# A change to a kernel

A Trainium2 kernel in raw Bass. Each change is traced through the code before it is run; then its result is given, and at the end why.

## The inputs

From the reference program:

~~~python
D_MODEL = 1024
BATCH = 1
SEQ = 256
DEPTH = 1
CHUNK = 64
N_MEM = 256
EPS = 1e-6
NEG_INF = -1e30
N_NORMS = 6
BRANCH_DIM = D_MODEL // 2
N_BRANCH = 3
HEAD_DIM = 64
A_Q_HEADS = BRANCH_DIM // HEAD_DIM
A_KV_HEADS = 2
A_GROUP = A_Q_HEADS // A_KV_HEADS
A_Q_DIM = A_Q_HEADS * HEAD_DIM
A_KV_DIM = A_KV_HEADS * HEAD_DIM
WINDOW = 128
WINDOW_CHUNKS = WINDOW // CHUNK
ATT_BLOCK = 128
SGU_CHUNK = 128
SGU_GROUPS = 4
SGU_DIM = BRANCH_DIM
SGU_GROUP_DIM = SGU_DIM // SGU_GROUPS
POOL_WINDOWS = (2, 4, 8, 16)
POOL_GROUPS = 4
POOL_DIM = BRANCH_DIM
POOL_GROUP_DIM = POOL_DIM // POOL_GROUPS
IN_SIZES = (A_Q_DIM, A_KV_DIM, A_KV_DIM, SGU_DIM, SGU_DIM, POOL_DIM, N_BRANCH * D_MODEL)
IN_DIM = A_Q_DIM + 2 * A_KV_DIM + 2 * SGU_DIM + POOL_DIM + N_BRANCH * D_MODEL
MEM_HEADS = 4
MEM_HEAD_DIM = 128
MEM_DIM = MEM_HEADS * MEM_HEAD_DIM
D_FF = 4 * D_MODEL
DEPTH_2 = 2
N_A = DEPTH_2 // 2
N_B = DEPTH_2 - N_A
N_HEADS = D_MODEL // HEAD_DIM
N_META = 16
BLOCK = 128
CONV_WIDTH = 3
def setup_inputs(seed=0):
    out = dict(first_inputs(seed))
    for name, value in second_inputs(seed + 1).items():
        if name != "x":
            out[name + "_2"] = value
    return out
def setup_inputs(seed=0):
    import zlib
    import numpy as np
    out = dict(_drawn_inputs(seed))
    spreads = {}
    factors = {'attn_sinks': 8.0,
     'norm_mix_g_2': 5.196,
     'norm_ffn_g_2': 4.959,
     'ffn_conv_b_2': 8.0,
     'rw_w1_2': 8.0,
     'rw_w2_2': 8.0,
     'rw_a0_2': 4.356,
     'rw_a1_2': 4.645,
     'rw_a2_2': 4.725,
     'rw_lnx_g_2': 64.0,
     'rw_lnx_b_2': 64.0,
     'kv_norm_g_2': 26.658,
     'final_norm_g_2': 8.082}
    for name, (base, spread) in spreads.items():
        noise = np.random.default_rng([zlib.crc32(name.encode()), seed]).standard_normal(out[name].shape)
        drawn = base * np.exp(spread * noise) if base else spread * noise
        out[name] = __import__('jax').numpy.asarray(drawn.astype(out[name].dtype))
    for name, factor in factors.items():
        out[name] = (out[name] * factor).astype(out[name].dtype)
    return out
~~~

## The kernel

This version passes the check below. Parts that the changes do not touch are left out, as marked.

~~~python
from contextlib import ExitStack
from dataclasses import dataclass
import numpy as np
import concourse.bass as bass
from concourse import mybir
ALU = mybir.AluOpType
ACT = mybir.ActivationFunctionType
F32 = mybir.dt.float32
AX_X = mybir.AxisListType.X
P = 128
D = 1024
KT = D // P
S = 256
META = 16
L = S + META
RING = 8
BLK = 8 * P
EPS = 1e-6
GN_EPS = 64e-5
NEG = -1e30
GB = 4
# ... lines 22 to 32 left out
FIRST = {}
_n = 0
for _name, _count in STREAM:
    FIRST[_name] = _n
# ... lines 37 to 46 left out
N_COLS = _n
CH = 64
LEVELS = (2, 4, 8, 16, 32)
NC = 5
def shape_constants():
# ... lines 52 to 54 left out
    parts = {
# ... lines 56 to 64 left out
        "pairs0": (h // 2 == t // 2) & (h > t) & (h < META),
        "ident64": h == t,
        "scan": np.tile(((np.arange(L) != 0) & (np.arange(L) % CH != META)).astype(np.float32), (P, 1)),
    }
    c2 = np.arange(2 * P)[None, :]
# ... lines 70 to 75 stand in the diff
    back[:16] = heads.transpose(2, 1, 0)
    parts["from_head"] = back.reshape(P, KT * P)
    parts["strict_neg"] = np.where(r < c, 0.0, NEG)
    parts["meta_rows"] = np.repeat(h < META, 8, axis=1)
    t = np.arange(16) + 1
    parts["inv_cnt"] = np.tile(np.concatenate([1.0 / np.minimum(t, w) for w in (2, 4, 8, 16)]), (P, 1))
    at, n = {}, 0
    for k, v in parts.items():
        at[k] = (n, n + v.shape[1])
        n += v.shape[1]
    return np.concatenate([np.asarray(v, np.float32) for v in parts.values()], axis=1), at
CONSTS, CONST_AT = shape_constants()
class Chain:
    def __init__(self, eng, sem):
        self.eng, self.sem, self.n, self.loop = eng, sem, 0, None
    def __call__(self, ins):
        ins.then_inc(self.sem, 1)
# ... lines 93 to 99 left out
class Marks:
    def __init__(self, sem, names):
        self.sem, self.names, self.next = sem, names.split(), 0
    def reach(self, ins, name):
        assert self.names[self.next % len(self.names)] == name, (self.names[self.next], name)
        self.next += 1
        ins.then_inc(self.sem, 1)
    def wait(self, eng, name, it=None):
        n = self.names.index(name) + 1
        eng.wait_ge(self.sem, n if it is None else it * len(self.names) + n)
class Steps:
    def __init__(self, sem, steps):
        self.sem, self.at, n = sem, {}, 0
        for step in steps.split():
            name, count = step.split(":")
            self.at[name], n = n, n + int(count)
    def wait(self, eng, name, n=1):
        eng.wait_ge(self.sem, self.at[name] + n)
# ... lines 118 to 146 left out
        self.t, self.width, self.at = tensor, width, 0
    def take(self, *dims):
        n = int(np.prod(dims))
        a = self.t[:, self.at:self.at + n]
        self.at += n
        assert self.at <= self.width, (self.at, self.width)
        if len(dims) == 2:
            return a.rearrange("p (a b) -> p a b", a=dims[0])
        if len(dims) == 4:
            return a.rearrange("p (a b c d) -> p a b c d", a=dims[0], b=dims[1], c=dims[2])
        if len(dims) == 3:
            return a.rearrange("p (a b c) -> p a b c", a=dims[0], b=dims[1])
        return a
def program(nc, stream, x_t, mem_t, meta_t, cols_d, consts_d, sinks_d, ws_t, b_sp, w_pool,
            w1_d, a1_d, g1_d, w2_d, a2_d, g2_d, out_t):
    with ExitStack() as ctx:
        def sem(name):
            return ctx.enter_context(nc.semaphore(name))
        ring = ctx.enter_context(nc.sbuf_tensor("ring", [P, RING, BLK], F32))
        consts = ctx.enter_context(nc.sbuf_tensor("consts", [P, CONSTS.shape[1]], F32))
        cols = ctx.enter_context(nc.sbuf_tensor("cols", [P, N_COLS], F32))
        res = ctx.enter_context(nc.sbuf_tensor("res", [P, KT, L], F32))
        small = ctx.enter_context(nc.sbuf_tensor("small", [P, 64], F32))
        rs = ctx.enter_context(nc.sbuf_tensor("rs", [P, L], F32))
        width = (212863 // 4) - (RING * BLK + CONSTS.shape[1] + N_COLS + KT * L + 64 + L) - 16
        width -= width % 8
        arena = ctx.enter_context(nc.sbuf_tensor("arena", [P, width], F32))
        ps = ctx.enter_context(nc.psum_tensor("ps", [P, 8, 512], F32))
        def const(name, rows=P):
            a, b = CONST_AT[name]
            return consts[0:rows, a:b]
        def col(name, k, rows=P):
            return cols[0:rows, COLS[name] + k:COLS[name] + k + 1]
        def col_wide(name, k, n, t):
            a = COLS[name] + k
            return cols[:, a:a + n].unsqueeze(2).to_broadcast([P, n, t])
        def over(a, n):
            return a.unsqueeze(1).to_broadcast([P, n, a.shape[1]])
        ident = const("ident")
# ... lines 186 to 203 left out
        lora_at = one.at
# ... lines 205 to 236 left out
        used = sem("blocks_used")
# ... lines 238 to 241 left out
        ev = {}
# ... lines 243 to 286 left out
        def product_at(y, i, p, more=1):
            bank, at = y.place[p]
# ... lines 289 to 294 left out
        def arrived(eng, b, it=None):
            v = 16 * (b // RING + 1)
            eng.wait_ge(landed[b % RING], v if it is None else it * 16 + v)
        two = Space(arena, width)
        ar = two.take(2, KT, L)
        bk = two.take(2, KT, L)
        kkn, r_y = ar[:, 0], ar[:, 1]
        bb, k2 = bk[:, 0], bk[:, 1]
        vv, gg = two.take(KT, L), two.take(KT, L)
        lw_at = two.at
        lw = two.take(KT, L)
        s16a, s16b = two.take(L), two.take(L)
        chunk_at = two.at
# ... lines 308 to 314 stand in the diff
        g2s, g2t = two.take(D), two.take(D)
# ... lines 316 to 321 stand in the diff
        epre, ep = lw, xm[0]
        two.at = lora_at + KT * (64 + 64 + 160) + 4 * D + 4 * KT * L
        en = two.take(KT, L)
        dec = two.take(KT, NC)
        two.at = chunk_at
        gram = [two.take(KT, 2, 2 * CH) for _ in range(NC)]
# ... lines 328 to 333 left out
        two.at = lw_at
# ... lines 335 to 345 left out
        at = KT * L * 3 + 4 * L + F2 * L
# ... lines 347 to 354 left out
        at = KT * L * 7 + 4 * L + F2 * L
# ... lines 356 to 360 left out
        at = three.at
# ... lines 362 to 391 left out
        assert four.at <= KT * L * 2 + 4 * L + F2 * L
        ZC = [0, L, L + L - P]
        for name in ("upq", "rw_r", "rw_k", "rw_v", "lora", "exp_kk", "exp_rk", "rw_o", "ffa_up", "ffa_down",
# ... lines 395 to 405 stand in the diff
            return t0, META if c == 0 else CH
        def levels_of(c):
            return LEVELS[:3] if c == 0 else LEVELS
# ... lines 409 to 411 left out
        u_ready, t_added = [sem(f"inv_u{i}") for i in range(2)], [sem(f"inv_added{i}") for i in range(2)]
        def past(c, more):
            return sum(len(levels_of(d)) + more for d in range(c % 2, c, 2))
# ... lines 415 to 419 left out
        o_ready, o_copied = sem("chunk_out"), sem("chunk_out_copied")
# ... lines 421 to 429 left out
        def take_wait(eng):
            eng.sem_inc(passed, 1)
        def gps(n, w=L):
            return ps[:, n, 0:w]
        def second_sync(sp):
            for i in range(4):
                sp.wait_ge(final, i + 1)
# ... lines 437 to 442 stand in the diff
                if k_mix > 1:
                    pe.wait_ge(mixed, k_mix)
                for k in range(KT):
                    if k_mix == 1 and k % 2 == 0:
                        pe.wait_ge(mix_part, k // 2 + 1)
                    last = mm(ps[0:m1 - m0, bank, 0:L], w[:, k, m0:m1], buf[:, k, :], k == 0, k == KT - 1)
# ... lines 449 to 451 left out
            lora_in(xm[1], a1s, 0, 64, 5, "a1", 2)
            pe.wait_ge(rooted, 9)
            lora_in(xm[2], g1s, 0, P, 6, None, 3)
            lora_in(xm[2], g1s, P, 160, 7, "g1", 3)
            pe.sem_inc(ev["rw_r"], GB)
            pe.sem_inc(ev["rw_k"], GB)
# ... lines 458 to 522 stand in the diff
                mm(gps(bank), const("mean"), sqb[:, 0, :], True, False)
                pe.wait_ge(res_sq, 8 * i + 8)
                mm(gps(bank), const("mean"), sqb[:, 7, :], False, True).then_inc(summed, 1)
            def ffn(name, i, before):
                up, down = name + "_up", name + "_down"
                pe.sem_inc(ev[up], GB)
# ... lines 529 to 574 left out
        def seven_products(pe, mm, name, second=None, only=None):
# ... lines 576 to 580 left out
            for i in y.pairs() if only is None else (only,):
# ... lines 582 to 585 left out
                for g, n in enumerate(y.groups):
                    b, done = y.block(i, g), 4 * y.group(i, g)
# ... lines 588 to 595 left out
                    for p in ORDER:
                        if p in (6, 7, 3):
                            pe.wait_ge(w_summed, done + {6: 2, 7: 3, 3: 4}[p])
                        bank = y.place[p][0]
# ... lines 600 to 612 left out
        def weight_sums(dve, tt, name, i, g):
            y = SEVEN[name]
            b, done = y.block(i, g), 4 * y.group(i, g)
# ... lines 616 to 629 left out
        def x_sums(link, tt, name, at=slice(None)):
# ... lines 631 to 636 left out
        def seven_vector(dve, tt, name, quads, then=None):
# ... lines 638 to 647 left out
        def chunk_tensor(pe, mm):
# ... lines 649 to 664 left out
            def slope(c):
                bank = 2 * (c % 2)
# ... lines 667 to 752 left out
            def answer(c):
# ... lines 754 to 759 left out
                for q in range(KT):
                    for p in range(2):
                        last = mm(ps[HALF[p], 5, q * CH:q * CH + w], uv[c % 2][:, q, p, :],
                                  gram[c][:, q, p, CH:CH + w], True, c == 0)
                    if c:
                        for p in range(2):
                            r = HALF[p]
# ... lines 767 to 772 stand in the diff
            grams(1)
            flip(0)
# ... lines 775 to 839 left out
            solve(3)
            grow_y(4, 32)
# ... lines 842 to 852 stand in the diff
            with eng.Fori(0, 2) as it:
                turn(2, it)
# ... lines 855 to 857 left out
        def unit(eng, s, u, it):
            if u >= 0:
                eng.wait_ge(s, u + 1 if it is None else it * 2 + (u + 1))
# ... lines 861 to 902 left out
        def load_lora(act):
            for dst, src in ((w1s, w1_d), (a1s, a1_d), (g1s, g1_d), (w2s[0:64, :], w2_d), (a2s[0:64, :], a2_d),
                             (g2s, g2_d[0:P, :]), (g2t[0:32, :], g2_d[P:160, :])):
                act.dma_start(dst, src).then_inc(ld_l, 16)
        def second_scalar(act, link, f, root, squares_of_res):
            cp = nc.scalar.copy
            squares_of_res(xm[0], res, res_up, 0)
            root(6, L, which=9)
            pe2.wait(act, "w1")
            act2m.reach(f(tw[0:64, :], ps[0:64, 4, 0:L], ACT.Tanh), "tw")
            pe2.wait(act, "a1")
# ... lines 914 to 948 stand in the diff
            root(7, L, which=11)
            for name in ("sb_k", "sb_v", "sb_q"):
# ... lines 951 to 957 left out
        def residual_scalar(act, f, name, gain, seven):
            for j in range(KT):
# ... lines 960 to 962 left out
                f(sqb[:, j, :], res[:, j, :], ACT.Square).then_inc(res_sq, 1)
                f(hf[:, j, :], res[:, j, :], ACT.Copy, scale=col(gain[0], gain[1] + j)).then_inc(res_scaled, 1)
        def ffn_scalar(act, f, root, name, layer, which):
# ... lines 966 to 969 left out
            for m in range(F2):
                if m % 2:
                    keep_first_product(act, name + "_up", m)
                for s in (2 * m, 2 * m + 1):
                    act.wait_ge(ev[name + "_up"], GB + s + 1)
                    act.wait_ge(ffm, m0 + m + 1)
                    f(cu[:, s % 4, :], uu[:, s % 4, :], ACT.Identity, scale=cols[:, wc + s:wc + s + 1],
                      bias=cols[:, bc + s:bc + s + 1]).then_inc(ffc, 1)
                act.wait_ge(conv_done, layer * 2 * F2 + 2 * m + 1)
                f(cu[:, (2 * m) % 4, :], cu[:, (2 * m) % 4, :], ACT.Silu).then_inc(ffs, 1)
        def chunk_scalar(act):
            f, cp = nc.scalar.activation, nc.scalar.copy
            def turn(c):
                if c < NC - 1:
# ... lines 984 to 986 left out
                    for p in range(2):
                        src = ps[:, 6 + p, :].rearrange("p (q j) -> p q j", q=KT)
                        if c:
                            ins = cp(low[c % 2][:, :, p, :], src)
                        else:
                            ins = f(low[0][:, :, p, :], src, ACT.Copy, scale=const("meta_rows")[:, 0:1])
# ... lines 993 to 996 left out
                for p in range(2):
                    s_ = HALF[1 - p]
                    cp(uv[c % 2][s_, :, p, :], ps[s_, 5, :].rearrange("p (q j) -> p q j", q=KT)).then_inc(v_copied, 1)
            def keys(c):
# ... lines 1001 to 1005 left out
                cp(akv[c % 2], ps[:, 6, :].rearrange("p (q j) -> p q j", q=KT)).then_inc(akv_copied, 1)
            def upper(c):
                act.wait_ge(uu_ready, c + 1)
                cp(uv[c % 2][HALF[1], :, 1, :], ps[HALF[1], 4, :].rearrange("p (q j) -> p q j", q=KT)
                   ).then_inc(u_upper, 1)
            def answer(c):
                t0, w = span_of(c)
# ... lines 1013 to 1023 stand in the diff
                unit(act, k_vt, u, it)
                unit(act, k_o, u - 2, it)
                nc.scalar.copy(vk2[:, b], ps[:, 7, 0:3 * P].rearrange("p (a b) -> p a b", a=3)).then_inc(k_vk, 1)
                unit(act, k_z, u, it)
                f(ee[b], ps[:, 2 * b:2 * b + 2, 0:ZW], ACT.Abs, scale=0.125).then_inc(k_abs, 1)
                unit(act, k_abs, u, it)
                f(ee[b], ee[b], ACT.Exp, scale=-1.0).then_inc(k_exp, 1)
                unit(act, k_exp, u, it)
                f(ee[b], ee[b], ACT.Ln, bias=one_c).then_inc(k_ln, 1)
            if 1 <= t <= 8:
                u, b = t - 1, (t - 1) % 2
                unit(act, k_arg, u, it)
# ... lines 1036 to 1041 stand in the diff
            link(tt(hn, res[:], col_wide("mix_g", 0, KT, L), ALU.mult))
            normed_to(hn, 9, L, 4)
            dve.wait_ge(normed, 2)
            for i in range(4):
                c = slice(2 * i, 2 * i + 2)
                link(tt(xx[:, c, :], hnp[:, c, 0:L], hn[:, c, :], ALU.subtract))
# ... lines 1048 to 1050 left out
                last.then_inc(mix_part, 1)
            dve.sem_inc(mixed, 1)
            for j, (which, buf) in enumerate(((4, 1), (5, 2), (0, 0), (2, 1), (3, 2)), 1):
                if j >= 3:
                    pe2.wait(dve, ("w1", "a1", "g1")[j - 3])
# ... lines 1056 to 1058 left out
                last.then_inc(mixed, 1)
            dve.wait_ge(mixed, 6)
            take("rw_r", FIRST["rw_r"], 8, r_y, L)
            dve.wait_ge(ev["lora"], GB + 8)
            link(ts(lw, lw, -float(np.exp(-0.5)), None, ALU.mult))
            for q in range(KT):
# ... lines 1065 to 1092 stand in the diff
            tt(bb, bb, en, ALU.mult)
            tt(k2, k2, en, ALU.mult)
            stt(out=kkn, in0=kkn, scalar=-1.0, in1=epre, op0=ALU.mult, op1=ALU.mult)
# ... lines 1096 to 1123 stand in the diff
                    tt(res[:, j, :], res[:, j, :], gps(j % GB), ALU.add).then_inc(ev[name], 1)
            def quads_to_res(name, i, which, queries=False):
                y = SEVEN[name]
# ... lines 1127 to 1160 left out
            def quads_scaled(name, i, dst):
# ... lines 1162 to 1166 left out
                dve.wait_ge(used, y.block(i + 1))
                dve.wait_ge(p1_kept, y.pair(i) + 1)
                link(tt(u2, p1, product_at(y, i, 6), ALU.add))
                tt(quarters[:, 2, :], p1, product_at(y, i, 2), ALU.add)
                link(tt(uv, two(7), over(u2, 2), ALU.add))
# ... lines 1172 to 1178 stand in the diff
            seven_vector(dve, tt, "rw_o", lambda i: quads_to_res("rw_o", i, 0))
            weight_sums(dve, tt, "ffa_up", 1, 0)
# ... lines 1181 to 1189 left out
            for j in range(2):
                dve.wait_ge(used, FIRST["sb_k"] + j + 1)
                tt(kT[:, j, :], gps(4 + j), rs[:, 0:L], ALU.mult).then_inc(ev["sb_k"], 1)
# ... lines 1193 to 1213 left out
            for i in range(4):
                part = hf[:, 2 * i:2 * i + 2, META:L]
                tt(part, part, over(rs[:, META:L], 2), ALU.mult).then_inc(final, 1)
        def ffn_vector(dve, link, tt, stt, name, layer, quads_scaled):
# ... lines 1218 to 1221 left out
            for m in range(F2):
# ... lines 1223 to 1226 left out
                else:
                    for s in (2 * m, 2 * m + 1):
                        dve.wait_ge(used, b + s + 1)
                        tt(uu[:, s % 4, :], gps(3 + 4 * (s % 2)), rs[:, 0:L], ALU.mult).then_inc(ev[up], 1)
                if m == F2 - 2:
                    weight_sums(dve, tt, down, 0, 0)
                for s in (2 * m, 2 * m + 1):
                    dve.wait_ge(ffc, layer * 2 * F2 + s + 1)
                    for back, tap in ((1, 1), (2, 0)):
                        at = wc + tap * 2 * F2 + s
                        c = cu[:, s % 4, back:L]
                        ins = stt(out=c, in0=uu[:, s % 4, 0:L - back], scalar=cols[:, at:at + 1], in1=c, op0=ALU.mult,
# ... lines 1239 to 1241 left out
                        else:
                            ins.then_inc(conv_done, 1)
                dve.wait_ge(conv_done, layer * 2 * F2 + 2 * m + 2)
                dve.wait_ge(ffs, layer * F2 + m + 1)
                tt(act2[:, m, :], cu[:, (2 * m) % 4, :], cu[:, (2 * m + 1) % 4, :], ALU.mult).then_inc(ffm, 1)
# ... lines 1247 to 1253 stand in the diff
            def grams(c):
                for hq in range(2):
                    dve.wait_ge(gram_ready, 2 * c + hq + 1)
                    for p in range(2):
                        tt(gram[c][:, 4 * hq:4 * hq + 4, p, :],
                           ps[:, 4 + 2 * hq + p, :].rearrange("p (q j) -> p q j", q=4),
                           over(const("causal" if c else "causal0"), 4), ALU.mult).then_inc(gram_masked, 1)
            def slope(c):
                dve.wait_ge(slope_ready, c + 1)
                if c >= 2:
                    dve.wait_ge(u_ready[c % 2], past(c, 1))
                tt(ysb[c % 2], blocks(2 * (c % 2)), over(const("pairs" if c else "pairs0"), KT),
                   ALU.mult).then_inc(y_masked[c % 2], 1)
                dve.wait_ge(y_masked[c % 2], past(c, 1) + 1)
                tt(tm[c % 2], ysb[c % 2], ident, ALU.add).then_inc(t_added[c % 2], 1)
            def flip(c):
                dve.wait_ge(u_ready[c % 2], past(c, 1) + 1)
# ... lines 1271 to 1356 left out
            grow_u(4, 16)
            lower(3)
# ... lines 1359 to 1366 stand in the diff
            if t <= 7:
                b = t % 2
# ... lines 1369 to 1376 left out
                ts(ll[b], z, 0.125, 0.0, ALU.mult, ALU.max).then_inc(k_zr, 1)
# ... lines 1378 to 1391 left out
            if t >= 2:
                u = t - 2
                unit(dve, k_o, u, it)
                dst = oT[:, u, :] if it is None else oT[:, bass.ds(it * 2 + u, 1), :]
# ... lines 1396 to 1454 left out
        def _(pe):
            def mm(out, lhs, rhs, start=True, stop=True):
                return nc.tensor.matmul(out, lhs, rhs, start=start, stop=stop)
            def tiles(name, b0, n, rhs, t, j0=0, norm=None, bank0=0, after=None):
                e = ev[name]
                def body(s, it=None):
                    b, j = b0 + s, j0 + s
                    arrived(pe, b, it)
                    pe.wait_ge(e, j + 1 if it is None else it * RING + (j + 1))
                    for k in range(KT):
                        if callable(norm) and s == 0:
                            norm(k)
                        elif norm and s == 0:
                            slice_done(norm_part, normed, norm, k)
                        last = mm(ps[:, bank0 + j % GB, 0:t], ring[:, b % RING, k * P:(k + 1) * P], rhs[:, k, :],
                                  k == 0, k == KT - 1)
                    last.then_inc(used, 1)
                turns = n // RING if n >= 2 * RING else 0
                head = n - turns * RING
                for s in range(head):
                    body(s)
                    if s == 0 and after:
                        after()
                if turns:
                    with pe.Fori(0, turns) as it:
                        for s in range(head, head + RING):
                            body(s, it)
# ... lines 1482 to 1514 left out
            pe.sem_inc(ev["gate"], GB)
            tiles("gate", FIRST["in"] + 18, 8, h, S)
# ... lines 1517 to 1527 left out
            tiles("gate", FIRST["in"] + 26, 16, h, S, j0=8)
# ... lines 1529 to 1708 left out
            def root(bank, t, scale=1.0, which=0):
                act.wait_ge(summed, which)
                f(rs[:, 0:t], ps[:, bank, 0:t], ACT.Sqrt, bias=eps_c, scale=scale).then_inc(rooted, 1)
# ... lines 1712 to 1794 left out
            def square(dst, src):
                f(dst, src, ACT.Square).then_inc(tail_act.sem, 1)
# ... lines 1797 to 1975 left out
            def take(name, b, n, dst, t, per=1):
                for j in range(n):
                    dve.wait_ge(used, b + per * (j + 1))
                    v.tensor_copy(dst[:, j, :], ps[:, j % GB, 0:t]).then_inc(ev[name], 1)
# ... lines 1980 to 2166 left out
    parts = {
        "in": blocks_of(w_in), "branch": pair(br), "out": blocks_of(a["w_out"][0]),
        "mem_kv": blocks_of(a["w_kv_mem"][0]), "mem_q": blocks_of(a["w_q_mem"][0]), "mem_o": pair(mem_o),
        "up": blocks_of(a["w_up"][0]), "down": deep_blocks(a["w_down"][0], 4),
        "rw_r": blocks_of(a["rw_wr_2"][0]), "rw_k": blocks_of(a["rw_wk_2"][0]),
        "rw_v": blocks_of(a["rw_wv_2"][0]), "rw_o": blocks_of(a["rw_wo_2"][0]),
# ... lines 2173 to 2183 left out
    g1 = a["rw_g1_2"][0]
    wide = lambda w: np.ascontiguousarray(w.reshape(KT, P, -1).transpose(1, 0, 2))
    ins = {
        "stream": stream, "x_t": feature_tiles(a["x"][0]), "mem_t": feature_tiles(a["mem"][0]),
        "meta_t": feature_tiles(a["meta_tokens_2"]), "cols": np.ascontiguousarray(cols),
        "consts": CONSTS, "sinks": np.tile(a["attn_sinks"], (P, 1)),
        "ws_t": np.ascontiguousarray(a["w_spatial"][0].transpose(2, 0, 1)),
        "b_sp": a["b_spatial"][0].reshape(1, 512),
# ... lines 2192 to 2203 left out
~~~

## The check

Each version is built for the chip and then run in the instruction-level simulator with its race detector on. The run must end, and the outputs must be finite and agree with the reference within bounds. A version can fail by a data race, a semaphore race, a deadlock, NaN or inf, wrong values, a read of memory that it has not written, or a refusal by the build. The simulator fills memory that was never written with NaN and refuses most reads of bytes that still belong to an earlier tile. The race detector takes semaphore waits and drains, with what follows from them, as order. Queue order serves between TensorE's matmuls and transposes, except in the row-tile case below; on another engine it does not order a compute instruction's write after an earlier compute instruction's read, whatever the distance. It also counts as data races, when nothing orders them, two engines on one PSUM bank and 32-partition quadrant, reads included; two matmuls from different row tiles of one tiling mode into one bank and quadrant; and two Pool instructions in which different Q7 cores both read or both write the same 16 partitions, the cores being counted from each operand's start partition. A wait on an engine's compute instruction covers its earlier compute instructions. Most reads of SBUF or PSUM bytes last written under another tensor's name are refused, padding included.

## Change 1, to the kernel above

~~~diff
--- before.py
+++ after.py
@@ -70,6 +70,7 @@
     parts["att1"] = np.where(((r < 64) & (c2 >= 192)) | ((r >= 64) & (c2 < 64)), NEG, 0.0)
     for m in LEVELS:
         parts[f"level{m}"] = (h // (2 * m) == t // (2 * m)) & (h % (2 * m) >= m) & (t % (2 * m) < m)
+    parts["centre"] = (r == c) - (r // CH == c // CH) / CH
     heads = (2 * np.arange(KT)[None, :, None] + r[:, :, None] // 64) == np.arange(16)[None, None, :]
     parts["to_head"] = heads.reshape(P, KT * 16)
     back = np.zeros((P, KT, P))
@@ -308,7 +309,7 @@
         hnp = two.take(KT, L + 1)
         assert two.at <= lora_at
         two.at = 4 * KT * L
-        tw, ta, tg0, tg1 = two.take(L), two.take(L), two.take(L), two.take(L)
+        tw, ta, tg1_first, tg0 = two.take(L), two.take(L), two.take(L), s16b
         two.at = lora_at
         w1s, a1s, g1s = two.take(KT, 64), two.take(KT, 64), two.take(KT, 160)
         w2s, a2s = two.take(D), two.take(D)
@@ -316,6 +317,7 @@
         assert two.at <= sq_at
         xx = two.take(KT, L)
         xm = [two.take(KT, L) for _ in range(3)]
+        tg1 = xm[1][:, 0, :]
         two.at = lora_at
         cum = two.take(KT, L)
         assert two.at <= lora_at + KT * (64 + 64 + 160)
@@ -395,11 +397,23 @@
                      "sb_k", "sb_v", "sb_q", "sb_o", "ffb_up", "ffb_down"):
             ev[name] = sem("ev_" + name)
         ld_l = sem("ld_lora")
-        mixed, mix_part, gated, centred_sq = sem("mixed"), sem("mixed_slices"), sem("gated"), sem("centred_squares")
-        lora_mm, head_mm, lnx, y_root = sem("lora_mm"), sem("head_mm"), sem("lnx"), sem("y_root")
-        pe2 = Marks(sem("time_mix_pe"), "w1 a1 g1 kk_sum rk_sum y_sum yv_sum")
-        act2m = Marks(sem("time_mix_act"), "tw ta tg tg1 kk_root")
-        dve2 = Marks(sem("time_mix_dve"), "kk_sq kk_floor kk_inv rk kkn rk_kept mu var y_inv")
+        mixed, mix_part, gated = sem("mixed"), sem("mixed_slices"), sem("gated")
+        lora_mm, head_mm = sem("lora_mm"), sem("head_mm")
+        pe2 = Marks(sem("time_mix_pe"), "heads_turned w1 a1 g1 kk_sum")
+        act2m = Marks(sem("time_mix_act"), "tw ta tg tg1 heads_kept kk_squared tg1_moved kk_root")
+        dve2 = Marks(sem("time_mix_dve"), "heads_scaled rk kk_floor kk_inv kkn")
+        y_pe = Steps(sem("y_pe"), "centred_a:4 sum_a:1 spread_a0:1 centred_b:1 spread_a1:1 sum_b:1 spread_a2:1 spread_a3:1 spread_b:1")
+        y_act = Steps(sem("y_act"), "squared_a:4 root_a:1 squared_b:1 root_b:1")
+        y_dve = Steps(sem("y_dve"), "gated_a:4 var_a:1 inv_a:1 gated_b:1 var_b:1 inv_b:1")
+        TA, TB = META + CH * (NC - 2), CH
+        PART_A, PART_B = slice(0, TA), slice(TA, L)
+        BANK_A, SPREAD_A = (2, 3, 0, 1), (2, 3, 7, 6)
+        rkv, y_sq, same_head = en, k2, w2s[:, 0:P]
+        head_at = lora_at + KT * (64 + 64 + 160) + 4 * D + 5 * KT * L + KT * NC
+        assert head_at + 6 * P <= width
+        def scaled_heads(n):
+            return (arena[:, head_at + n * P:head_at + (n + 1) * P] if n < 6 else rs[:, (n - 6) * P:(n - 5) * P])[0:16, :]
+        heads_by_gain = xm[2][:, 0, 0:KT * 16].rearrange("p (n h) -> p n h", n=KT)
         HALF = [slice(0, CH), slice(CH, P)]
         def span_of(c):
             t0 = 0 if c == 0 else META + CH * (c - 1)
@@ -437,6 +451,10 @@
                 sp.dma_start(out_t[:, 2 * i:2 * i + 2, :], hf[:, 2 * i:2 * i + 2, META:L]).then_inc(stored, 16)
             sp.wait_ge(stored, 16 * 4)
         def second_tensor(pe, mm, tiles, total):
+            dve2.wait(pe, "heads_scaled")
+            for n in range(KT):
+                last = nc.tensor.transpose(ps[0:16, n // 4, (n % 4) * P:(n % 4 + 1) * P], heads_by_gain[:, n, :], ident)
+            pe2.reach(last, "heads_turned")
             total(6, xm[0], KT, L, "r1", squares=(0, 5))
             pe.wait_ge(ld_l, 16 * 7)
             def lora_in(buf, w, m0, m1, bank, mark, k_mix):
@@ -458,65 +476,88 @@
             pe.sem_inc(ev["rw_v"], GB)
             pe.sem_inc(ev["lora"], GB)
             pe.wait_ge(mixed, 4)
-            tiles("rw_r", FIRST["rw_r"], 8, xm[0], L)
-            def lora_out(w, src, j0, w_b=None, src_b=None):
-                for n in range(KT):
-                    j = j0 + n
-                    pe.wait_ge(ev["lora"], j + 1)
-                    o = gps(4 + j % GB)
-                    last = mm(o, w[0:src.shape[0], n * P:(n + 1) * P], src, True, w_b is None)
-                    if w_b is not None:
-                        last = mm(o, w_b[0:32, n * P:(n + 1) * P], src_b, False, True)
-                    last.then_inc(lora_mm, 1)
+            act2m.wait(pe, "heads_kept")
             act2m.wait(pe, "tg1")
-            lora_out(w2s, tw[0:64, :], 0)
+            def beside(n):
+                return 4 + n % GB
+            def lora_out(j, bank, freed, w, src, w_b=None, src_b=None):
+                n = j % 8
+                pe.wait_ge(*freed)
+                last = mm(gps(bank), w[0:src.shape[0], n * P:(n + 1) * P], src, True, w_b is None)
+                if w_b is not None:
+                    last = mm(gps(bank), w_b[0:32, n * P:(n + 1) * P], src_b, False, True)
+                last.then_inc(lora_mm, 1)
+            for n in range(KT):
+                tiles("rw_r", FIRST["rw_r"] + n, 1, xm[0], L, j0=n)
+                lora_out(n, beside(n), (ev["lora"], n + 1), w2s, tw[0:64, :])
             pe.wait_ge(ev["rw_r"], GB + 8)
             pe.wait_ge(mixed, 5)
-            tiles("rw_k", FIRST["rw_k"], 8, xm[1], L)
-            lora_out(a2s, ta[0:64, :], 8)
-            def to_heads(src, bank, mark, done=None):
-                for n in range(KT):
-                    if done is not None:
-                        pe.wait_ge(done, n + 1)
-                    last = mm(ps[0:16, bank, 0:L], const("to_head")[:, n * 16:(n + 1) * 16], src[:, n, :],
-                              n == 0, n == KT - 1)
-                pe2.reach(last, mark)
-            def from_heads(src, name, j0=0):
-                for n in range(KT):
-                    pe.wait_ge(ev[name], j0 + n + 1)
-                    mm(gps(4 + n % GB), const("from_head")[0:16, n * P:(n + 1) * P], src[0:16, :]
-                       ).then_inc(head_mm, 1)
+            for n in range(KT):
+                tiles("rw_k", FIRST["rw_k"] + n, 1, xm[1], L, j0=n)
+                lora_out(8 + n, beside(n), (ev["lora"], 8 + n + 1), a2s, ta[0:64, :])
             pe.wait_ge(ev["rw_k"], GB + 8)
-            dve2.wait(pe, "kk_sq")
-            to_heads(xx, 0, "kk_sum")
-            lora_out(g2s, tg0[:, :], 16, g2t, tg1[0:32, :])
             pe.wait_ge(mixed, 6)
+            def value_block(n, at, freed):
+                tiles("rw_v", FIRST["rw_v"] + n, 1, xm[2], L, j0=n)
+                if n == 0:
+                    act2m.wait(pe, "tg1_moved")
+                lora_out(16 + n, beside(at), freed, g2s, tg0[:, :], g2t, tg1[0:32, :])
+            value_block(0, 0, (ev["lora"], GB + 13))
+            act2m.wait(pe, "kk_squared")
+            pe.wait_ge(ev["lora"], GB + 14)
+            for n in range(KT):
+                last = mm(ps[0:16, beside(1), 0:L], const("to_head")[:, n * 16:(n + 1) * 16], xx[:, n, :],
+                          n == 0, n == KT - 1)
+            pe2.reach(last, "kk_sum")
+            value_block(1, 2, (ev["lora"], GB + 15))
+            value_block(2, 3, (ev["lora"], GB + 16))
             dve2.wait(pe, "kk_inv")
+            for n in range(KT):
+                if n == 1:
+                    dve2.wait(pe, "kk_floor")
+                elif n < 4:
+                    pe.wait_ge(ev["lora"], GB + 17 + (n + 1) // 2)
+                else:
+                    pe.wait_ge(ev["exp_kk"], n - 3)
+                mm(gps(beside(4 + n)), const("from_head")[0:16, n * P:(n + 1) * P], s16a[0:16, :]).then_inc(head_mm, 1)
+            value_block(3, 12, (ev["exp_kk"], 5))
+            value_block(4, 13, (ev["exp_kk"], 6))
+            dve2.wait(pe, "rk")
+            for n in range(KT):
+                if n < 2:
+                    pe.wait_ge(ev["exp_kk"], 7 + n)
+                elif n < 4:
+                    pe.wait_ge(ev["lora"], GB + 18 + n)
+                else:
+                    pe.wait_ge(ev["exp_rk"], n - 3)
+                mm(gps(beside(14 + n)), same_head, hnp[:, n, 0:L]).then_inc(head_mm, 1)
+            for n in range(5, 8):
+                value_block(n, 17 + n, (ev["exp_rk"], n))
+            pe.wait_ge(ev["rw_v"], GB + 8)
+            pe.wait_ge(ev["exp_rk"], 8)
             pe.wait_ge(ev["lora"], GB + 24)
-            pe.sem_inc(ev["exp_kk"], GB)
-            from_heads(s16a, "exp_kk")
-            tiles("rw_v", FIRST["rw_v"], 8, xm[2], L)
-            pe.wait_ge(ev["exp_kk"], GB + 8)
-            dve2.wait(pe, "rk")
-            to_heads(hnp[:, :, 0:L], 5, "rk_sum")
-            pe.wait_ge(ev["rw_v"], GB + 8)
-            dve2.wait(pe, "rk_kept")
             chunk_tensor(pe, mm)
-            pe.wait_ge(o_copied, NC)
-            to_heads(r_y, 4, "y_sum")
-            dve2.wait(pe, "mu")
-            from_heads(s16a, "exp_kk", 8)
-            to_heads(lw, 0, "yv_sum", centred_sq)
-            dve2.wait(pe, "y_inv")
-            from_heads(s16a, "exp_kk", 16)
-            pe.wait_ge(ev["exp_kk"], GB + 24)
-            pe.sem_inc(ev["exp_rk"], GB)
-            from_heads(s16b, "exp_rk")
+            def first_outputs(j, part, freed, g0, slices):
+                b = FIRST["rw_o"] + j
+                if g0 == 0:
+                    arrived(pe, b)
+                for k in range(KT):
+                    if j == 0:
+                        pe.wait_ge(gated, g0 + k // slices + 1)
+                    last = mm(ps[:, j, part], ring[:, b % RING, k * P:(k + 1) * P], bb[:, k, part],
+                              k == 0, k == KT - 1)
+                if freed:
+                    last.then_inc(used, 1)
+            y_dve.wait(pe, "gated_b")
+            first_outputs(0, PART_A, False, 0, 2)
+            y_dve.wait(pe, "inv_b")
+            for n in range(KT):
+                last = mm(ps[:, 5, n * TB:(n + 1) * TB], scaled_heads(n), s16a[0:16, PART_B])
+            last.then_inc(y_pe.sem, 1)
+            first_outputs(1, PART_A, False, 0, 2)
+            for j in range(2):
+                first_outputs(j, PART_B, True, 4, 4)
             pe.sem_inc(ev["rw_o"], GB)
-            def gated_slice(k):
-                if k % 2 == 0:
-                    pe.wait_ge(gated, k // 2 + 1)
-            tiles("rw_o", FIRST["rw_o"], 2, bb, L, norm=gated_slice)
             seven_products(pe, mm, "rw_o")
             def total_of(i, bank):
                 pe.wait_ge(sq_added, i + 1)
@@ -767,6 +808,14 @@
                             last = mm(ps[r, 5, q * CH:q * CH + w], states[(c - 1) % 2][r, q, :],
                                       ar[r, 1, q, t0:t0 + w], False, True)
                 last.then_inc(o_ready, 1)
+            def centre_a(i):
+                if i == 0:
+                    pe.wait_ge(o_copied, NC - 1)
+                mm(ps[:, BANK_A[i], 0:2 * TA], const("centre"), r_y[:, 2 * i:2 * i + 2, PART_A]).then_inc(y_pe.sem, 1)
+            def spread_a(i):
+                for n in (2 * i, 2 * i + 1):
+                    last = mm(ps[:, SPREAD_A[i], (n % 2) * TA:(n % 2 + 1) * TA], scaled_heads(n), s16a[0:16, PART_A])
+                last.then_inc(y_pe.sem, 1)
             grams(0)
             slope(0)
             slope(1)
@@ -842,11 +891,33 @@
             gain(3)
             answer(3)
             grow_u(4, 32)
+            centre_a(0)
+            centre_a(1)
             turn(4)
+            pe.wait_ge(t_added[0], past(4, 2) + 2 + len(levels_of(4)))
+            centre_a(2)
+            centre_a(3)
             keys(4)
             recall(4)
+            y_act.wait(pe, "squared_a", 4)
+            for n in range(KT):
+                last = mm(ps[0:16, 7, 0:TA], const("to_head")[:, n * 16:(n + 1) * 16], y_sq[:, n, PART_A],
+                          n == 0, n == KT - 1)
+            last.then_inc(y_pe.sem, 1)
             solve(4)
             answer(4)
+            y_dve.wait(pe, "inv_a")
+            spread_a(0)
+            pe.wait_ge(o_copied, NC)
+            mm(ps[:, 0, :], const("centre"), r_y[:, :, PART_B]).then_inc(y_pe.sem, 1)
+            spread_a(1)
+            y_act.wait(pe, "squared_b")
+            for n in range(KT):
+                last = mm(ps[0:16, 4, 0:TB], const("to_head")[:, n * 16:(n + 1) * 16], y_sq[:, n, PART_B],
+                          n == 0, n == KT - 1)
+            last.then_inc(y_pe.sem, 1)
+            spread_a(2)
+            spread_a(3)
         def stick_units(eng, turn):
             turn(0, None)
             turn(1, None)
@@ -914,35 +985,53 @@
             act2m.reach(cp(ta[0:64, :], ps[0:64, 5, 0:L]), "ta")
             pe2.wait(act, "g1")
             act2m.reach(f(tg0, ps[:, 6, 0:L], ACT.Sigmoid), "tg")
-            act2m.reach(f(tg1[0:32, :], ps[0:32, 7, 0:L], ACT.Sigmoid), "tg1")
-            for j in range(24):
-                if j == 8:
+            act2m.reach(f(tg1_first[0:32, :], ps[0:32, 7, 0:L], ACT.Sigmoid), "tg1")
+            pe2.wait(act, "heads_turned")
+            for n in range(KT):
+                last = cp(scaled_heads(n), ps[0:16, n // 4, (n % 4) * P:(n % 4 + 1) * P])
+            act2m.reach(last, "heads_kept")
+            def lora_kept(j, bank):
+                act.wait_ge(lora_mm, j + 1)
+                n = j % 8
+                if j < 8:
+                    ins = f(lw[:, n, :], gps(bank), ACT.Sigmoid, bias=col("w0", n))
+                elif j < 16:
+                    ins = f(bb[:, n, :], gps(bank), ACT.Sigmoid, bias=col("a0", n))
+                else:
+                    ins = cp(gg[:, n, :], gps(bank))
+                ins.then_inc(ev["lora"], 1)
+            def value_kept(n):
+                act.wait_ge(used, FIRST["rw_v"] + n + 1)
+                cp(vv[:, n, :], gps(n % GB)).then_inc(ev["rw_v"], 1)
+            for n in range(KT):
+                lora_kept(n, 4 + n % GB)
+            for n in range(KT):
+                if n == 2:
                     act.wait_ge(decays_summed, 1)
                     f(ep, cum, ACT.Exp).then_inc(decays_up, 1)
                     f(en, cum, ACT.Exp, scale=-1.0).then_inc(decays_up, 1)
                     f(epre, epre, ACT.Exp).then_inc(decays_up, 1)
-                if j == 16:
-                    dve2.wait(act, "kk_floor")
-                    act2m.reach(f(s16a[0:16, :], s16a[0:16, :], ACT.Sqrt), "kk_root")
-                act.wait_ge(lora_mm, j + 1)
-                n, src = j % 8, gps(4 + j % GB)
-                if j < 8:
-                    ins = f(lw[:, n, :], src, ACT.Sigmoid, bias=col("w0", n))
-                elif j < 16:
-                    ins = f(bb[:, n, :], src, ACT.Sigmoid, bias=col("a0", n))
-                else:
-                    ins = cp(gg[:, n, :], src)
-                ins.then_inc(ev["lora"], 1)
-            for j in range(8):
-                act.wait_ge(used, FIRST["rw_v"] + j + 1)
-                cp(vv[:, j, :], gps(j % GB)).then_inc(ev["rw_v"], 1)
+                act.wait_ge(ev["rw_k"], GB + n + 1)
+                last = f(xx[:, n, :], k2[:, n, :], ACT.Square, scale=col("k_k", n))
+                if n == KT - 1:
+                    act2m.reach(last, "kk_squared")
+                lora_kept(8 + n, 4 + n % GB)
+            act.wait_ge(used, FIRST["rw_k"] + 8)
+            act2m.reach(cp(tg1[0:32, :], tg1_first[0:32, :]), "tg1_moved")
+            value_kept(0)
+            lora_kept(16, 4)
+            dve2.wait(act, "kk_floor")
+            act2m.reach(f(s16a[0:16, :], s16a[0:16, :], ACT.Sqrt), "kk_root")
+            for n, at in ((1, 2), (2, 3), (3, 12), (4, 13)):
+                value_kept(n)
+                lora_kept(16 + n, 4 + at % GB)
+            for n in range(KT):
+                act.wait_ge(head_mm, KT + n + 1)
+                cp(hnp[:, n, 0:L], gps(4 + (14 + n) % GB)).then_inc(ev["exp_rk"], 1)
+            for n in range(5, 8):
+                value_kept(n)
+                lora_kept(16 + n, 4 + (17 + n) % GB)
             chunk_scalar(act)
-            dve2.wait(act, "var")
-            f(s16a[0:16, :], s16a[0:16, :], ACT.Sqrt).then_inc(y_root, 1)
-            for n in range(KT):
-                act.wait_ge(ev["exp_kk"], GB + 16 + n + 1)
-                ins = f(kkn[:, n, :], kkn[:, n, :], ACT.Identity, scale=col("lnx_g", n), bias=col("lnx_b", n))
-                ins.then_inc(lnx, 1)
             residual_scalar(act, f, "rw_o", ("ffn_g", 0), seven=1)
             ffn_scalar(act, f, root, "ffa", 0, 10)
             residual_scalar(act, f, "ffa_down", ("kv_g", 0), seven=0)
@@ -1013,11 +1102,30 @@
                 act.wait_ge(o_ready, c + 1)
                 cp(ar[:, 1, :, t0:t0 + w], ps[:, 5, :].rearrange("p (q j) -> p q j", q=KT)[:, :, 0:w]
                    ).then_inc(o_copied, 1)
+            def squared_a(i):
+                y_pe.wait(act, "centred_a", i + 1)
+                f(y_sq[:, 2 * i:2 * i + 2, PART_A], ps[:, BANK_A[i], 0:2 * TA].rearrange("p (n t) -> p n t", n=2),
+                  ACT.Square).then_inc(y_act.sem, 1)
+            def root(name, part):
+                y_dve.wait(act, "var_" + name)
+                f(s16a[0:16, part], s16a[0:16, part], ACT.Sqrt).then_inc(y_act.sem, 1)
+            f(small[0:16, 60:61], small[0:16, 0:1], ACT.Sqrt)
             for c in range(NC):
                 turn(c)
+                if c == NC - 1:
+                    squared_a(0)
+                    squared_a(1)
                 keys(c)
+                if c == NC - 1:
+                    squared_a(2)
+                    squared_a(3)
                 upper(c)
+                if c == NC - 1:
+                    root("a", PART_A)
                 answer(c)
+            y_pe.wait(act, "centred_b")
+            f(y_sq[:, :, PART_B], ps[:, 0, :].rearrange("p (n t) -> p n t", n=KT), ACT.Square).then_inc(y_act.sem, 1)
+            root("b", PART_B)
         def stick_scalar(act, f, t, it):
             if t <= 7:
                 u, b = t, t % 2
@@ -1036,6 +1144,8 @@
                 f(ee[b], zs[b], ACT.Exp).then_inc(k_w, 1)
         def second_vector(dve, link, v, tt, stt, ts, inverse_root, residual, normed_to, take):
             cpv = v.tensor_copy
+            dve2.reach(tt(heads_by_gain, const("to_head").rearrange("p (n h) -> p n h", n=KT),
+                          col_wide("lnx_g", 0, KT, 16), ALU.mult), "heads_scaled")
             dve.wait_ge(sqd, 5)
             link(v.memset(hnp[:, :, 0:1], 0.0))
             hn = hnp[:, :, 1:L + 1]
@@ -1065,28 +1175,29 @@
                 ins = v.tensor_tensor_scan(cum[:, q, :], const("scan"), lw[:, q, :], 0.0, ALU.mult, ALU.add)
             link(ins)
             tt(epre, cum, lw, ALU.subtract).then_inc(decays_summed, 1)
-            take("rw_k", FIRST["rw_k"], 8, k2, L)
-            dve.wait_ge(ev["rw_k"], GB + 8)
-            link(tt(kkn, k2, col_wide("k_k", 0, KT, L), ALU.mult))
-            dve2.reach(tt(xx, kkn, kkn, ALU.mult), "kk_sq")
-            pe2.wait(dve, "kk_sum")
-            dve2.reach(ts(s16a[0:16, :], ps[0:16, 0, 0:L], 1e-24, None, ALU.max), "kk_floor")
-            act2m.wait(dve, "kk_root")
-            dve2.reach(v.reciprocal(s16a[0:16, :], s16a[0:16, :]), "kk_inv")
+            for n in range(KT):
+                dve.wait_ge(used, FIRST["rw_k"] + n + 1)
+                cpv(k2[:, n, :], gps(n % GB)).then_inc(ev["rw_k"], 1)
+                dve.wait_ge(ev["rw_k"], GB + n + 1)
+                ts(kkn[:, n, :], k2[:, n, :], col("k_k", n), None, ALU.mult)
+            link(tt(same_head, ident, const("centre"), ALU.subtract))
+            ts(same_head, same_head, 64.0, None, ALU.mult)
             dve.wait_ge(ev["lora"], GB + 16)
             link(stt(out=hnp[:, :, 0:L], in0=bb, scalar=-1.0, in1=col_wide("k_a", 0, KT, L), op0=ALU.add,
                      op1=ALU.mult))
             link(stt(out=k2, in0=hnp[:, :, 0:L], scalar=1.0, in1=k2, op0=ALU.add, op1=ALU.mult))
-            link(tt(hnp[:, :, 0:L], r_y, k2, ALU.mult))
-            dve2.reach(tt(hnp[:, :, 0:L], hnp[:, :, 0:L], col_wide("r_k", 0, KT, L), ALU.mult), "rk")
-            def heads_times(dst, src, name, mm0, op=ALU.mult, ext=None):
-                for n in range(KT):
-                    dve.wait_ge(head_mm, mm0 + n + 1)
-                    tt(dst[:, n, :], src[:, n, :], gps(4 + n % GB), op).then_inc(ev[name], 1)
-                    if ext is not None:
-                        ext(n)
-            heads_times(kkn, kkn, "exp_kk", 0)
-            dve.wait_ge(ev["exp_kk"], GB + 8)
+            for n in range(KT):
+                last = stt(out=hnp[:, n, 0:L], in0=r_y[:, n, :], scalar=col("r_k", n), in1=k2[:, n, :], op0=ALU.mult,
+                           op1=ALU.mult)
+            dve2.reach(last, "rk")
+            pe2.wait(dve, "kk_sum")
+            dve2.reach(ts(s16a[0:16, :], ps[0:16, 5, 0:L], 1e-24, None, ALU.max), "kk_floor")
+            act2m.wait(dve, "kk_root")
+            dve2.reach(v.reciprocal(s16a[0:16, :], s16a[0:16, :]), "kk_inv")
+            for n in range(KT):
+                dve.wait_ge(head_mm, n + 1)
+                tt(kkn[:, n, :], kkn[:, n, :], gps(4 + (4 + n) % GB), ALU.mult).then_inc(ev["exp_kk"], 1)
+            dve.wait_ge(ev["exp_kk"], 8)
             dve2.reach(tt(bb, kkn, bb, ALU.mult), "kkn")
             dve2.wait(dve, "kkn")
             dve.wait_ge(decays_up, 3)
@@ -1096,28 +1207,43 @@
             v.tensor_copy(dec, ep[:, :, META - 1:L:CH])
             link(tt(r_y, r_y, ep, ALU.mult))
             dve.sem_inc(scan_fed, 1)
-            pe2.wait(dve, "rk_sum")
-            dve2.reach(cpv(s16b[0:16, :], ps[0:16, 5, 0:L]), "rk_kept")
-            chunk_vector(dve, link, v, tt, cpv)
-            dve.wait_ge(o_copied, NC)
-            pe2.wait(dve, "y_sum")
-            dve2.reach(ts(s16a[0:16, :], ps[0:16, 4, 0:L], 1.0 / 64, None, ALU.mult), "mu")
-            def square(n):
-                dve.wait_ge(ev["exp_kk"], GB + 8 + n + 1)
-                tt(lw[:, n, :], kkn[:, n, :], kkn[:, n, :], ALU.mult).then_inc(centred_sq, 1)
-            heads_times(kkn, r_y, "exp_kk", 8, ALU.subtract, square)
-            pe2.wait(dve, "yv_sum")
-            dve2.reach(ts(s16a[0:16, :], ps[0:16, 0, 0:L], 1.0 / 64, GN_EPS, ALU.mult, ALU.add), "var")
-            dve.wait_ge(y_root, 1)
-            dve2.reach(v.reciprocal(s16a[0:16, :], s16a[0:16, :]), "y_inv")
-            heads_times(kkn, kkn, "exp_kk", 16)
-            heads_times(r_y, vv, "exp_rk", 24)
-            dve.wait_ge(lnx, 8)
-            dve.wait_ge(ev["exp_rk"], GB + 8)
-            for i in range(4):
-                c = slice(2 * i, 2 * i + 2)
-                link(tt(kkn[:, c, :], kkn[:, c, :], r_y[:, c, :], ALU.add))
-                tt(bb[:, c, :], kkn[:, c, :], gg[:, c, :], ALU.mult).then_inc(gated, 1)
+            for n in range(KT):
+                dve.wait_ge(ev["exp_rk"], n + 1)
+                dve.wait_ge(ev["rw_v"], GB + n + 1)
+                dve.wait_ge(ev["lora"], GB + 16 + n + 1)
+                link(tt(rkv[:, n, :], vv[:, n, :], hnp[:, n, 0:L], ALU.mult))
+                stt(out=rkv[:, n, :], in0=rkv[:, n, :], scalar=col("lnx_b", n), in1=gg[:, n, :], op0=ALU.add,
+                    op1=ALU.mult)
+            def gate(name, src, part, ns):
+                tt(kkn[:, ns, part], src, gg[:, ns, part], ALU.mult).then_inc(y_dve.sem, 1)
+            def variance(name, bank, part, t):
+                y_pe.wait(dve, "sum_" + name)
+                ts(s16a[0:16, part], ps[0:16, bank, 0:t], 1.0 / 64, GN_EPS, ALU.mult, ALU.add).then_inc(y_dve.sem, 1)
+            def inverse(name, part):
+                y_act.wait(dve, "root_" + name)
+                v.reciprocal(s16a[0:16, part], s16a[0:16, part]).then_inc(y_dve.sem, 1)
+            def outputs(src, part, ns):
+                link(tt(kkn[:, ns, part], kkn[:, ns, part], src, ALU.mult))
+                tt(bb[:, ns, part], kkn[:, ns, part], rkv[:, ns, part], ALU.add).then_inc(gated, 1)
+            def gate_a(i):
+                y_act.wait(dve, "squared_a", i + 1)
+                gate("a", ps[:, BANK_A[i], 0:2 * TA].rearrange("p (n t) -> p n t", n=2), PART_A, slice(2 * i, 2 * i + 2))
+            def outputs_a(i):
+                y_pe.wait(dve, f"spread_a{i}")
+                outputs(ps[:, SPREAD_A[i], 0:2 * TA].rearrange("p (n t) -> p n t", n=2), PART_A, slice(2 * i, 2 * i + 2))
+            chunk_vector(dve, link, v, tt, cpv, gate_a, variance, inverse)
+            outputs_a(0)
+            y_act.wait(dve, "squared_b")
+            gate("b", ps[:, 0, :].rearrange("p (n t) -> p n t", n=KT), PART_B, slice(0, KT))
+            outputs_a(1)
+            variance("b", 4, PART_B, TB)
+            inverse("b", PART_B)
+            outputs_a(2)
+            outputs_a(3)
+            y_pe.wait(dve, "spread_b")
+            for i in range(2):
+                outputs(ps[:, 5, 4 * TB * i:4 * TB * (i + 1)].rearrange("p (n t) -> p n t", n=4), PART_B,
+                        slice(4 * i, 4 * i + 4))
             def add_to_res(name, i):
                 for j in range(2):
                     dve.wait_ge(used, FIRST[name] + j + 1)
@@ -1172,7 +1298,7 @@
                 tt(quarters[:, 0:4:3, :], uv, two(4), ALU.add)
                 link(tt(quarters[:, 1, :], uv[:, 0, :], product_at(y, i, 5), ALU.add))
                 tt(dst, dst, over(rs[:, 0:L], 2), ALU.mult).then_inc(ev[name], 2)
-            dve.wait_ge(gated, 4)
+            dve.wait_ge(gated, 6)
             x_sums(link, tt, "rw_o")
             weight_sums(dve, tt, "rw_o", 1, 0)
             add_to_res("rw_o", 0)
@@ -1247,7 +1373,7 @@
                 if m % 4 == 3 or m == F2 - 1:
                     dve.wait_ge(ffm, layer * (2 + F2) + 2 + m + 1)
                     x_sums(link, tt, down, slice(m // 4 * 2, (m + 1) // 2))
-        def chunk_vector(dve, link, v, tt, cpv):
+        def chunk_vector(dve, link, v, tt, cpv, gate_a, variance, inverse):
             def blocks(bank):
                 return ps[:, bank, :].rearrange("p (q j) -> p q j", q=KT)
             ident = over(const("ident64"), KT)
@@ -1359,8 +1485,14 @@
             grow_y(4, 32)
             gain(3)
             grow_u(4, 32)
+            gate_a(0)
+            gate_a(1)
             recall(4)
+            gate_a(2)
+            gate_a(3)
             lower(4)
+            variance("a", 7, PART_A, TA)
+            inverse("a", PART_A)
         def stick_vector(dve, t, it, v, tt, stt, ts, cpv):
             diag = [(ZC[i], min(P, L - i * P)) for i in range(3)]
             rest = [(P, L), (L + P, L + P + META)]
~~~

### Trace

1. Hunks in order.
 - `centre` adds 128 columns to `consts`; `width` shrinks by as much.
 - `tg0` becomes `s16b`; `tg1_first` is `vv[:, 2]`; `tg1` is `xm[1][:, 0, :]`.
 - New Marks and Steps lists; `rkv` = `en`, `y_sq` = `k2`, `same_head` in `w2s`; `scaled_heads` in six arena blocks and `rs`.
 - PE: eight transposes into banks 0 and 1; lora products interleaved per block in banks 4 to 7; output norm split into PART_A (0:208) and PART_B (208:272); `first_outputs`.
 - chunk_tensor: `centre_a`, `sum_a`, `spread_a`, the B products.
 - ACT: `heads_kept`, per-block copies, squares, roots, a dummy Sqrt.
 - DVE: gain-scaled heads, per-block `k2`, `rkv`, gates, outputs; `gated` now reaches 6.

2. Scaled heads. DVE writes `heads_by_gain` in `xm[2]`, and PE transposes it after `dve2.wait(pe, "heads_scaled")`. Does mixing overwrite `xm[2]` too early? `total(6...)` follows the transposes on PE, and DVE mixes only after the root of that total. A wait on it covers the earlier PE reads. ACT writes blocks 6 and 7 into `rs` (2 × 128 = 256 of 272 columns) after `pe2.wait(act, "g1")`; g1 needs the mixes, made after the last norm read of `rs`. Banks 0 and 1 are handed to rw_r by `act2m.wait(pe, "heads_kept")`.

3. Mark orders. DVE reaches heads_scaled, rk, kk_floor, kk_inv, kkn. PE reaches heads_turned, w1, a1, g1, kk_sum. ACT reaches tw, ta, tg, tg1, heads_kept, kk_squared, tg1_moved, kk_root. All match the strings, so `reach` does not assert.

4. Lora banks, with `ev["lora"]` starting at GB = 4. Product 0 waits for 1 and product 4 for 5 (copy 0 out of bank 4). Product 12 waits for 13 = GB+9, copy 8, bank 4. `value_block(0, 0, GB+13)` follows copy 12 out of bank 4; kk_sum in bank 5 waits for GB+14; blocks 1 and 2 use banks 6 and 7 after GB+15 and GB+16. In the head loop, n=0 (bank 4) rests on kk_inv, which needs kk_root, issued by ACT after copy 16; that copy reads bank 4 and is an earlier instruction of ACT. n=1 waits for kk_floor's read of bank 5; n=2 and 3 wait for GB+18 and GB+19 (banks 6, 7).

5. Later trips. `value_block(3, 12)` takes bank 4 after exp_kk 5, block 4 bank 5 after 6. The rk loop: n=0 bank 6 after exp_kk 7, n=2 bank 4 after GB+20, n=3 bank 5 after GB+21, n=7 bank 5 after exp_rk 4. Blocks 5, 6, 7 use banks 6, 7, 4 after exp_rk 5, 6, 7; the last users were rk 4, 5, 6. Readers use the same formulas. The removed `sem_inc` on exp_kk agrees with the unbiased counts.

6. Can the three queues wait in a ring? ACT copies 0 to 7, then needs `ev["rw_k"]` 5, which DVE gives after `decays_summed`; that needs lora GB+8 only. DVE reaches rk before it waits for kk_sum. PE's block 1 needs copy 14, available before ACT's wait for kk_floor. No ring appears.

7. Reused SBUF. `vv[:, 2]` holds `tg1_first` and is rewritten by `value_kept(2)` on ACT itself; queue order would not suffice. That copy needs block 2 of rw_v, which PE issues after `act2m.wait(pe, "tg1_moved")`. `tg1` lies in `xm[1]`, guarded by `used` for all rw_k blocks. `same_head` overwrites `w2s` after DVE saw rw_k products issued behind the last use of w2s; it fills all 128 partitions. ACT's squares read `k2`; DVE rewrites it after lora GB+16, an ACT increment later than square 7.

8. `gram[0]` starts at `chunk_at`, on top of `hnp`. Does DVE's mask write overtake its own reads of `hnp`? Each read is inside `link(tt(rkv..., hnp...))`. Link's body is partly left out, but its calls chain dependent DVE steps by its semaphore; that orders the reads first. `rkv` lies behind `xm[2]`, past the printed gram space; placements of the other chunk buffers are left out, as are those at `lw_at` that border `s16a`.

9. Norm counts. PE emits four centred_a, sum_a, spread_a0, centred_b, spread_a1, sum_b, spread_a2, spread_a3, spread_b, exactly the y_pe list. ACT and DVE match y_act and y_dve. The wait on `t_added[0]` is (3+2)+(5+2)+2+5 = 19; of the two increments besides the levels per chunk, `slope`'s is printed and the other is assumed, in lines left out.

10. Early overwrites for PART_A: `y_sq` is `k2[..., 0:208]`, `gate_a` writes `kkn[..., 0:208]`. PE work on chunks 0 to 3 precedes `centre_a`; chunk 4 is 208:272. The PART_B writes follow centred_b, issued after `answer(4)`. `r_y` up to 208 is complete at o_copied 4.

11. PSUM here. ACT squares a bank, then DVE gates it after squared_a(i+1), never together. `spread_a` into banks 2, 3, 7, 6 follows inv_a, behind the gates and the read of bank 7. Bank 0 is reused by centred_b after inv_a. Sum_b in bank 4 follows o_copied 5. Whether `gain(3)` reads bank 2 or 3 is in lines left out. Widths are 416 and 512 columns, within one bank.

12. DVE read-after-write on `kkn`: the gates precede var_a, ACT's root waits for it, and DVE waits for root_a, so the chain covers them. Between `outputs` steps a link stands.

13. `first_outputs`: A waits for gated 1 to 4, and bank 0 for gated_b; B waits for 5 and 6. B's start flag in the same bank clears bits, not data, as the Trainium skill's PSUM page says, and group A is finished by then. `used` rises once per block. `dve.wait_ge(gated, 6)` equals 4 + 2.

14. Arithmetic: ((v·rk)+b)·gate plus centred·gate·(inverse·gain) equals the former sum. `same_head` = 64·(I − centre) gives ones inside a head. The dummy Sqrt reads `small[0:16, 0:1]`, whose writer is left out; its output at column 60 has no printed reader.

15. Weighing. No printed line shows a fault. Riskiest are `centre_a(0)` and `(1)` into banks 2 and 3 during the chunk loop, closed as far as visible by `pe.wait_ge(o_copied, NC - 1)`, which follows chunk 3's answer. The unseen parts are that bank's other users, the chunk buffers near `s16a` and `rkv`, and the assert on `head_at + 6 * P`. The forecast is that it passes; a data race would be next.

Verdict before the run: it passes the check (chance of passing: 70 in 100).

### Result

The version passed the check. It also gave the right result on a Trainium2 chip.

## Why change 1 passed

A near version failed with a data race:

~~~text
RaceCondition: Single-core race (core 0)
WRITE(arena) without proper synchronization with prior op READ(arena) which is PE instruction #1976, but this WRITE is only synchronized with PE instructions through #1975.
Prior Instruction I-2957 :  PE Matmult wait:S[ev_lora]>=20 out=[dt.float32@ps_set+3584:[[4096, 128], [1, 272]]] in=[dt.float32@arena_set+9248:[[38376, 128], [1, 272]], dt.float32@arena_set+24896:[[38376, 128], [1, 128]]] start_tensor_calc=True stop_tensor_calc=False tile_size=(128, 128) tile_position=(0, 0) 
[cut]
~~~

From that version to this one:

~~~diff
--- before.py
+++ after.py
@@ -310,5 +310,5 @@
         assert two.at <= lora_at
         two.at = 4 * KT * L
-        tw, ta, tg0, tg1 = two.take(L), two.take(L), two.take(L), two.take(L)
+        tw, ta, tg1_first, tg0 = two.take(L), two.take(L), two.take(L), s16b
         two.at = lora_at
         w1s, a1s, g1s = two.take(KT, 64), two.take(KT, 64), two.take(KT, 160)
@@ -318,4 +318,5 @@
         xx = two.take(KT, L)
         xm = [two.take(KT, L) for _ in range(3)]
+        tg1 = xm[1][:, 0, :]
         two.at = lora_at
         cum = two.take(KT, L)
@@ -400,5 +401,5 @@
         lora_mm, head_mm = sem("lora_mm"), sem("head_mm")
         pe2 = Marks(sem("time_mix_pe"), "heads_turned w1 a1 g1 kk_sum")
-        act2m = Marks(sem("time_mix_act"), "tw ta tg tg1 heads_kept kk_squared kk_root")
+        act2m = Marks(sem("time_mix_act"), "tw ta tg tg1 heads_kept kk_squared tg1_moved kk_root")
         dve2 = Marks(sem("time_mix_dve"), "heads_scaled rk kk_floor kk_inv kkn")
         y_pe = Steps(sem("y_pe"), "centred_a:4 sum_a:1 spread_a0:1 centred_b:1 spread_a1:1 sum_b:1 spread_a2:1 spread_a3:1 spread_b:1")
@@ -499,4 +500,6 @@
             def value_block(n, at, freed):
                 tiles("rw_v", FIRST["rw_v"] + n, 1, xm[2], L, j0=n)
+                if n == 0:
+                    act2m.wait(pe, "tg1_moved")
                 lora_out(16 + n, beside(at), freed, g2s, tg0[:, :], g2t, tg1[0:32, :])
             value_block(0, 0, (ev["lora"], GB + 13))
@@ -983,5 +986,5 @@
             pe2.wait(act, "g1")
             act2m.reach(f(tg0, ps[:, 6, 0:L], ACT.Sigmoid), "tg")
-            act2m.reach(f(tg1[0:32, :], ps[0:32, 7, 0:L], ACT.Sigmoid), "tg1")
+            act2m.reach(f(tg1_first[0:32, :], ps[0:32, 7, 0:L], ACT.Sigmoid), "tg1")
             pe2.wait(act, "heads_turned")
             for n in range(KT):
@@ -1014,4 +1017,6 @@
                     act2m.reach(last, "kk_squared")
                 lora_kept(8 + n, 4 + n % GB)
+            act.wait_ge(used, FIRST["rw_k"] + 8)
+            act2m.reach(cp(tg1[0:32, :], tg1_first[0:32, :]), "tg1_moved")
             value_kept(0)
             lora_kept(16, 4)
~~~

It could most easily have broken where the `rw_v` blocks are interleaved with the gate products. `vv` starts at `4 * KT * L` = 8704, so the near version's `tw, ta, tg0, tg1` were `vv` blocks 0 to 3. Its message names a matmul reading arena offset 9248 (`vv[:, 2]`, its `tg0`) into offset 3584, bank 7, after `ev_lora` 20: product 18, in `value_block(2, 3, (ev["lora"], GB + 16))`. The unnamed write is likely `value_kept(2)`: its wait on `used` covers the block's tiles, issued just before that product, which fits #1975 against #1976. Products 19 to 23 read `tg0` later still.

In this version `tg0` is `s16b`, which no printed line rewrites before the products end, since the old `rk_kept` copy is removed. `tg1` is copied from `vv[:, 2]` to `xm[1][:, 0, :]` after `act.wait_ge(used, FIRST["rw_k"] + 8)`, so the `rw_k` reads of `xm[1]` are over. `act2m.wait(pe, "tg1_moved")` in block 0 puts the copy before its first PE reader and before `value_kept(2)`. `tw` and `ta` are read out by products 0 to 15, ahead of the `rw_v` blocks. The deciding rule is the message's: a write must be synchronized with the earlier read.

The trace in hindsight. Step 7 decided it: it placed `tg1_first` in `vv[:, 2]` and closed the copy with `tg1_moved`. It never asked what protects `tg0`, whose old place the near version's race names; step 1 only lists the move to `s16b`.

Step 6 is false in "needs lora GB+8 only": before `decays_summed` DVE also waits for `mixed` 6 and, in `take("rw_r", ...)`, for `used`. Step 8 is false in "Each read is inside": the `k2` step `stt(out=k2, in0=hnp[:, :, 0:L], ...)` reads `hnp` too, under its own link.

Steps 8, 9, 11 and 14 leaned on left-out lines; the pass settles them for the simulator. Step 15's doubt on the assert: the message's 24896 gives `lora_at` 20288, so `head_at + 6 * P` = 37608 + 768 = 38376, equal to the printed row.

To carry over. When product and copy loops are interleaved block by block, list every scratch operand that aliases the copy's destination, and check that its last reader, not just the same block's tiles, is covered by the copy's wait.
